# A change to a kernel

A Trainium2 kernel in raw Bass. Each change is traced through the code before it is run; then its result is given, and at the end why.

## The inputs

From the reference program:

~~~python
D_MODEL = 1024
BATCH = 1
SEQ = 128
DEPTH = 2
DEC_BATCH = 1
DEC_SEQ = 512
PAST_LEN = 128
GRID_W = 64
H_A = 4
DK_A = 128
DV_A = 128
CONV_K = 3
CHUNK = 64
H_B = 4
DQK_B = 64
DV_B = 2 * DQK_B
H_C = 8
NOPE_C = 128
ROPE_C = 64
V_C = 128
Q_LORA = 384
KV_LORA = 256
D_FF = 2816
N_EXPERTS = 8
TOP_K = 2
D_FF_EXPERT = 1408
ROPE_BASE = 10000.0
Q_BLOCK = 128
EPS = 1e-6
EVEN_IN_SIZES = (H_A * DK_A, H_A * DK_A, H_A * DV_A, H_A * DV_A, H_A, H_A, H_A, H_A,
                 H_B * 2 * DQK_B, H_B * 2 * DQK_B, H_B * DV_B)
EVEN_IN = sum(EVEN_IN_SIZES)
ODD_IN = Q_LORA + KV_LORA + ROPE_C
kernel_name = 'hybrid_deltanet_diffattn_mla_dit_step'
f32 = jnp.float32
~~~

The reference program's inputs, by name, type and shape:

~~~text
x_prompt: float32 [1, 128, 1024]
x_sample: float32 [1, 512, 1024]
state_delta: float32 [1, 1, 2, 4, 128, 128]
cache_diff_k: float32 [1, 1, 4, 128, 128]
cache_diff_v: float32 [1, 1, 4, 128, 128]
cache_mla_ckv: float32 [1, 1, 128, 256]
cache_mla_krope: float32 [1, 1, 128, 64]
c: float32 [1, 1024]
c_ctx: float32 [1024]
mod_w: float32 [2, 1024, 6144]
mod_b: float32 [2, 6144]
norm_mix: float32 [2, 1024]
norm_ffn: float32 [2, 1024]
final_norm: float32 [1024]
ev_w_in: float32 [1, 1024, 3600]
ev_conv_w: float32 [1, 3, 1536]
ev_a_log: float32 [1, 2, 4]
ev_dt_bias: float32 [1, 2, 4]
ev_onorm: float32 [1, 128]
ev_lambda: float32 [1, 4, 64]
ev_subln: float32 [1, 128]
ev_w_out: float32 [1, 1024, 1024]
ffn_w_gu: float32 [1, 1024, 5632]
ffn_w_down: float32 [1, 2816, 1024]
od_w_in: float32 [1, 1024, 704]
od_q_norm: float32 [1, 384]
od_kv_norm: float32 [1, 256]
od_w_uq: float32 [1, 384, 1536]
od_w_ukv: float32 [1, 256, 2048]
od_w_out: float32 [1, 1024, 1024]
moe_router: float32 [1, 1024, 8]
moe_w_gu: float32 [1, 8, 1024, 2816]
moe_w_down: float32 [1, 8, 1408, 1024]
~~~

## The kernel

This version passes the check below. Parts that the changes do not touch are left out, as marked.

~~~python
from contextlib import ExitStack
import numpy as np
import concourse.bass as bass
from concourse import mybir
ALU = mybir.AluOpType
ACT = mybir.ActivationFunctionType
AX = mybir.AxisListType
F32 = mybir.dt.float32
U32 = mybir.dt.uint32
P = 128
D = 1024
KD = D // P
SEQ, DEC_SEQ, PAST = 128, 512, 128
T = SEQ + DEC_SEQ
NT = T // P
HT = T // 2
TK = T + PAST
SEGS = ((0, SEQ, 0), (SEQ, T, 1))
H = 4
HC = 8
ROPE = 64
FC = 2816 // P
NE = 8
EC = 1408 // P
WS = 5
WB = 2048
LEVELS = 7
NEG = -30000.0
EPS = 1e-6
LAM_INIT = 0.8 - 0.6
LK = 11
C_ID, C_ONE, C_TRI, C_NEG, C_LVL, C_ROT = 0, 128, 256, 512, 768, 768 + LEVELS * 256
C_IOTA = C_ROT + 128
C_EPS = C_IOTA + 8
C_COLS = C_EPS + 1
S_NORM, S_MODB, S_CONV = 0, 40, 136
S_ONORM, S_SUBLN, S_QN, S_KVN, S_DTB, S_ALOG, S_C = 172, 173, 174, 177, 179, 187, 195
S_COLS = S_C + 16
class Ring:
    def __init__(self, slots):
        self.slots, self.used, self.stages = slots, [0] * slots, {}
    def plan(self, stage, each, turns=1):
        per = [(each - s + self.slots - 1) // self.slots for s in range(self.slots)]
        self.stages[stage] = (list(self.used), per, each, turns)
        self.used = [u + turns * p for u, p in zip(self.used, per)]
    def use(self, stage, j, turn=0):
        before, per, _, _ = self.stages[stage]
        s = j % self.slots
        return s, turn * per[s] + before[s] + j // self.slots
class Steps:
    def __init__(self, eng, sem):
        self.eng, self.sem, self.n, self.off = eng, sem, 0, 0
    def did(self, ins):
        ins.then_inc(self.sem, 1)
        self.n += 1
    def sync(self):
        self.eng.wait_ge(self.sem, self.n + self.off)
    def then(self, ins):
        self.did(ins)
        self.sync()
    def loop(self, turn, each):
        self.start, self.off = self.n, turn * each
    def end(self, each, turns):
        assert self.n - self.start == each, (self.n - self.start, each)
        self.n, self.off = self.start + each * turns, 0
def spread(ap, axis, n):
    v = ap.unsqueeze(axis)
    shape = list(v.shape)
    shape[axis] = n
    return v.broadcast_to(shape)
def attention_items(heads):
    return [(h, t) for h in range(heads) for t in range(NT)]
def attention_plan(heads, streams):
    items = attention_items(heads)
    plan = []
    for i in range(len(items) + 2):
        if i < len(items):
            plan += [("scores", i, s) for s in range(streams)]
        if 1 <= i <= len(items):
            plan.append(("turn", i - 1, 0))
        if i >= 2:
            plan.append(("values", i - 2, 0))
    return plan
def program(nc, I, O):
    with ExitStack() as ctx:
        def sb(name, shape, dt=F32):
            return ctx.enter_context(nc.sbuf_tensor(name, shape, dt))
        def sem(name):
            return ctx.enter_context(nc.semaphore(name))
        wring = sb("wring", [P, WS, WB])
        xT = sb("xT", [P, KD * T])
        hT = sb("hT", [P, KD, T])
        tmp = sb("tmp", [P, KD * T])
        arena = sb("arena", [P, 25600])
        cst = sb("cst", [P, C_COLS])
        cossin = sb("cossin", [P, 2, DEC_SEQ])
        wsm = sb("wsm", [P, S_COLS])
# ... lines 98 to 105 left out
        gates_sb = sb("gates_sb", [P, 5 * 16])
        dsm = sb("dsm", [P, 7, 2, NT, H])
        att = sb("att", [P, 16])
        osd = sb("osd", [P, NT * H])
        ps = ctx.enter_context(nc.psum_tensor("ps", [P, 4, 1024], F32))
        def pair(slot, n=HT):
            return ps[:, slot, :].rearrange("p (b n) -> p b n", b=2)[:, :, 0:n]
        ident, ones = cst[:, C_ID:C_ID + P], cst[:, C_ONE:C_ONE + P]
        tri = [cst[:, C_TRI + d * P:C_TRI + (d + 1) * P] for d in range(2)]
        rot = cst[:, C_ROT:C_ROT + P]
        iota8 = cst[:, C_IOTA:C_IOTA + 8]
        eps = cst[:, C_EPS:C_EPS + 1]
        cos, sin = cossin[:, 0, :], cossin[:, 1, :]
        def chunks(base, n, width):
            return arena[:, base:base + n * width].rearrange("p (n w) -> p n w", n=n)
        xc = xT[:, :].rearrange("p (k t) -> p k t", k=KD)
# ... lines 122 to 130 left out
        dE, dM, dC, dD, dT1 = (tmp[:, i * 1024:(i + 1) * 1024] for i in range(5))
        Sst = [hT[:, :, :].rearrange("p k t -> p (k t)")[:, i * 1024:(i + 1) * 1024] for i in range(2)]
        actT = chunks(0, FC, T)
        yacc = chunks(11 * T, NT, D)
        sg = tmp[:, 0:2 * T].rearrange("p (b t) -> p b t", b=2)
        qn, qr, kn, vC = chunks(0, HC, T), chunks(5120, 4, T), chunks(7680, HC, TK), chunks(13824, NT + 1, 1024)
        krT, ckv, cq = arena[:, 19968:19968 + TK], chunks(20736, 2, TK), chunks(22272, 3, T)
# ... lines 138 to 143 left out
        ps_full = [sem(f"ps_full{s}") for s in range(4)]
        ps_free = [sem(f"ps_free{s}") for s in range(4)]
# ... lines 146 to 156 left out
            sem(n) for n in ("gb_ready", "e_in", "e_out", "c_ready", "dt_ready"))
        s_zero, r_ready, vd_ready = sem("s_zero"), sem("r_ready"), sem("vd_ready")
        os_ready, od_ready, on_ready = sem("os_ready"), sem("od_ready"), sem("on_ready")
        top_ready, top_exp, yacc_zero = sem("top_ready"), sem("top_exp"), sem("yacc_zero")
        kv_out, state_out, mla_out, y_out = (sem(n) for n in ("kv_out", "state_out", "mla_out", "y_out"))
        R = Ring(4)
        plan_b, plan_c = attention_plan(H, 2), attention_plan(HC, 1)
        rope_order = [("P", 0)] + [x for c in range(1, 8) for x in (("P", c), ("R", c - 1))] + [("R", 7)]
        uq_order = [("P", 0)] + [x for c in range(1, 4) for x in (("P", c), ("R", c - 1))] + [("R", 3)]
        DL = 4 + 3 * (LEVELS - 1) - 1
        SCAN = [(0, 0), (1, 4), (2, 3), (3, 2), (4, 1)]
        for stage, each, turns in (
                ("lam", 2, 1), ("mod", 2, 12), ("norm0", 1, 1), ("qkv", 12, 1), ("z", 4, 1), ("gat", 1, 1),
                ("qk", 16, 1), ("vb", NT, 1), ("l2", 8, 1), ("att0", len(plan_b), 1), ("obn", H, 1),
                ("cum", 1, 1), ("tri", DL * NT, 1), ("scan", 5 * NT, 1), ("onrm", NT, 1), ("eo", 4, 2),
                ("norm1", 1, 1), ("fgu", 2 * EC, 2), ("fdn", 2, 4),
                ("norm2", 1, 1), ("oi", 7, 1), ("mlan", 2, 1), ("uqn", HC, 1), ("uqr", 8, 1), ("kn", HC, 1),
                ("vv", NT + 1, 1), ("att1", len(plan_c), 1), ("oo", 4, 2),
                ("norm3", 1, 1), ("rt", 1, 1), ("moe", 2 * EC + 6, NE), ("yt", KD, 1), ("norm4", 1, 1)):
            R.plan(stage, each, turns)
        def take(stage, j, turn=0):
            s, n = R.use(stage, j, turn)
            if not (isinstance(n, int) and n == 0):
                nc.tensor.wait_ge(ps_free[s], n)
            return s
        def full(eng, stage, j, turn=0):
            s, n = R.use(stage, j, turn)
            eng.wait_ge(ps_full[s], n + 1)
            return s
        def done(eng, stage, j, turn=0):
            s, n = R.use(stage, j, turn)
            eng.wait_ge(ps_free[s], n + 1)
        W = Ring(WS)
        loads = {
# ... lines 191 to 203 left out
            "vv": (I["w_ukv"][1:2], WB, 1, 1, lambda j: ("vv", NT)),
            "oo": (I["w_oo"], WB, 2, 2, lambda j: ("oo", 2 * j + 1)),
            "rt": (I["w_rt"], 64, 1, 1, lambda j: ("rt", 0)),
            "moe": (None, WB, EC + 6, NE, lambda j: ("moe", 2 * j + 1 if j < EC else 2 * EC + 3 * ((j - EC) // 3) + 2)),
        }
        history = [[] for _ in range(WS)]
        for stage, (_, _, each, turns, _) in loads.items():
            W.plan(stage, each, turns)
            for turn in range(turns):
                for j in range(each):
                    history[j % WS].append((stage, j, turn))
        def block(stage, j, turn=0):
            s, n = W.use(stage, j, turn)
            nc.tensor.wait_ge(w_full[s], 16 * (n + 1))
            return wring[:, s, :]
        def load(sync, stage, j, turn=0):
            dram, size, each, _, _ = loads[stage]
            s, n = W.use(stage, j, turn)
            if isinstance(turn, int):
                held = history[s][n - 1] if n else None
            elif j >= WS:
                held = (stage, j - WS, turn)
            else:
                held = (stage, max(i for i in range(each) if i % WS == s), turn - 1)
            if held:
                pstage, pj = loads[held[0]][4](held[1])
                full(sync, pstage, pj, held[2])
            if stage == "moe":
                if j < EC:
                    src = I["w_mgu"][bass.ds(turn * EC + j, 1), :, :]
                else:
                    half, part = (j - EC) // 3, (j - EC) % 3
                    size = 4 * 512 if part < 2 else 3 * 512
                    src = I["w_mdn"][bass.ds(turn * 2 + half, 1), :, part * WB:part * WB + size]
            else:
                src = dram[bass.ds(turn * each + j, 1), :, 0:size]
            sync.dma_start(wring[:, s, 0:size], src.rearrange("a p n -> p (a n)")).then_inc(w_full[s], 16)
        def load_stage(sync, stage):
            each, turns = loads[stage][2:4]
            ahead = min(WS, each)
            for j in range(ahead):
                load(sync, stage, j, 0)
            if turns > 1:
                with sync.Fori(0, turns - 1) as turn:
                    for j in range(ahead, each):
                        load(sync, stage, j, turn)
                    for j in range(ahead):
                        load(sync, stage, j, turn + 1)
            for j in range(ahead, each):
                load(sync, stage, j, turns - 1)
        def mm(out, lhsT, rhs, first, last):
            return nc.tensor.matmul(out, lhsT, rhs, start=first, stop=last)
        def pe_linear(stage, j, turn, weights, source, n=HT):
            s = take(stage, j, turn)
            out = pair(s, n)
            nk = len(weights)
            for half in range(2):
                for k in range(nk):
                    last = mm(out[:, half, :], weights[k], source(k, half * n, half * n + n), k == 0, k == nk - 1)
            last.then_inc(ps_full[s], 1)
            return s
        def from_h(k, a, b):
            return hT[:, k, a:b]
        def cols(w, nk, width, c):
            return [w[:, k * width + c * P:k * width + (c + 1) * P] for k in range(nk)]
        def pe_lam():
# ... lines 270 to 306 left out
        def act_norm(act, n, x_done):
            x_done(act)
            for k in range(KD):
                nc.scalar.activation(tc[:, k, :], xc[:, k, :], ACT.Square).then_inc(sq_ready, 1)
            s = full(act, f"norm{n}", 0)
            nc.scalar.activation(std[:, :].rearrange("p (b n) -> p b n", b=2), pair(s), ACT.Sqrt,
                                 bias=eps, scale=1.0 / D).then_inc(ps_free[s], 1)
            if n < 4:
                m = (0, 3, 6, 9)[n]
                if n == 0:
                    act.wait_ge(modA_ready, 1)
                for k in range(KD):
                    act.wait_ge(hs_ready, 8 * n + k + 1)
                    for a, b, c in SEGS:
                        last = nc.scalar.activation(hT[:, k, a:b], hT[:, k, a:b], ACT.Identity,
                                                    bias=modcol[:, m * 16 + 2 * k + c:m * 16 + 2 * k + c + 1])
                    last.then_inc(h_ready, 1)
# ... lines 324 to 331 left out
        def dve_norm(dve, st, n):
            done(dve, f"norm{n}", 0)
            st.then(nc.vector.reciprocal(std[:, :], std[:, :]))
            if n == 0:
                dve.wait_ge(modA_ready, 1)
            for k in range(KD):
                for a, b, c in (SEGS if n < 4 else ((0, T, 0),)):
                    A = modA[:, n, k, c:c + 1] if n < 4 else wsm[:, S_NORM + 32 + k:S_NORM + 33 + k]
                    last = nc.vector.scalar_tensor_tensor(hT[:, k, a:b], xc[:, k, a:b], A, std[:, a:b],
                                                          ALU.mult, ALU.mult)
                last.then_inc(hs_ready, 1)
# ... lines 343 to 441 left out
        def dve_rope(st, raw_in, dst, s, prompt=True):
# ... lines 443 to 514 left out
                        done(nc.tensor, stage, at[("turn", i, 0)])
# ... lines 516 to 582 left out
        TR = {n: i for i, n in enumerate(["tok", "gram", "grow", "C0"])}
# ... lines 584 to 645 left out
                    done(nc.tensor, "tri", prod(t, "C0" if lv == 1 else ("X", lv - 1)))
# ... lines 647 to 651 left out
                    done(nc.tensor, "tri", prod(t, ("T1", lv)))
                    if lv > 1:
                        done(nc.tensor, "tri", prod(t, ("XT", lv - 1)))
# ... lines 655 to 734 left out
        def pe_scan():
            nc.tensor.wait_ge(s_zero, 1)
            nc.tensor.wait_ge(state_in, 16)
            done(nc.tensor, "tri", prod(NT - 1, ("XT", LEVELS - 1)))
            for i, tiles in enumerate(SCAN):
                S = Sst[min(i, 1)]
# ... lines 741 to 768 left out
        def dve_scan(dve, st):
            dve.wait_ge(decay_out, 1)
            seen = set()
            for i, tiles in enumerate(SCAN):
                S = Sst[min(i, 1)]
# ... lines 774 to 840 left out
        def dve_residual(dve, stage, each, turns, gate):
            with dve.Fori(0, turns) as turn:
                for j in range(each):
                    s = full(dve, stage, j, turn)
                    c = turn * each + j
                    for a, b, at, grp in ((0, SEQ, 0, 0), (SEQ, HT, SEQ, 1), (HT, T, 512, 1)):
                        xs = xT[:, bass.ds(c * T + a, b - a)]
                        last = nc.vector.scalar_tensor_tensor(xs, ps[:, s, at:at + b - a],
                                                              modcol[:, bass.ds(c * 2 + (gate * 16 + grp), 1)], xs,
                                                              ALU.mult, ALU.add)
                    last.then_inc(ps_free[s], 1)
# ... lines 852 to 864 left out
        def act_gate(act, stage, j, turn):
            if j >= 2:
                done(act, stage, 2 * (j - 2) + 1, turn)
            else:
                done(act, stage, 2 * (EC - 1 - j) + 1, turn - 1)
            s = full(act, stage, 2 * j, turn)
            nc.scalar.activation(sg[:, j % 2, :].rearrange("p (b n) -> p b n", b=2), pair(s), ACT.Silu
                                 ).then_inc(ps_free[s], 1)
        def dve_up(dve, stage, j, turn, out):
            done(dve, stage, 2 * j, turn)
            s = full(dve, stage, 2 * j + 1, turn)
            nc.vector.tensor_tensor(out.rearrange("p (b n) -> p b n", b=2),
                                    sg[:, j % 2, :].rearrange("p (b n) -> p b n", b=2), pair(s), ALU.mult
                                    ).then_inc(ps_free[s], 1)
# ... lines 879 to 953 left out
            for t in range(NT + 1):
                s = full(dve, "vv", t)
                nc.vector.tensor_copy(vC[:, t, :], ps[:, s, :]).then_inc(ps_free[s], 1)
        rt = gates_sb[:, 0:NT * NE].rearrange("p (t e) -> p t e", e=NE)
        top = tmp[:, 2 * T:2 * T + NT * 8].rearrange("p (t e) -> p t e", e=8)
        topi = tmp[:, 2 * T + 64:2 * T + 64 + NT * 8].bitcast(U32).rearrange("p (t e) -> p t e", e=8)
        topf = tmp[:, 2 * T + 128:2 * T + 128 + NT * 8].rearrange("p (t e) -> p t e", e=8)
        tw = tmp[:, 2 * T + 192:2 * T + 192 + 3 * NT].rearrange("p (i t) -> p i t", i=3)
        oh = tmp[:, 2 * T + 256:2 * T + 256 + NT * NE].rearrange("p (t e) -> p t e", e=NE)
        def pe_router():
            nc.tensor.wait_ge(h_ready, 32)
            w, s = block("rt", 0), take("rt", 0)
            for t in range(NT):
                for k in range(KD):
                    last = mm(ps[:, s, t * NE:(t + 1) * NE], hT[:, k, t * P:(t + 1) * P], w[:, k * NE:(k + 1) * NE],
                              k == 0, k == KD - 1)
            last.then_inc(ps_full[s], 1)
        def dve_router(dve, st):
            nc.vector.memset(yacc, 0.0).then_inc(yacc_zero, 1)
            s = full(dve, "rt", 0)
            nc.vector.tensor_copy(gates_sb[:, 0:NT * NE], ps[:, s, 0:NT * NE]).then_inc(ps_free[s], 1)
            done(dve, "rt", 0)
            for t in range(NT):
                last = nc.vector.max(top[:, t, :], rt[:, t, :])
            st.then(last)
            for t in range(NT):
                st.then(nc.vector.max_index(topi[:, t, :], top[:, t, :], rt[:, t, :]))
            nc.vector.tensor_copy(topf, topi)
            nc.vector.tensor_tensor(tw[:, 0, :], top[:, :, 1], top[:, :, 0], ALU.subtract).then_inc(top_ready, 1)
            dve.wait_ge(top_exp, 1)
            st.then(nc.vector.tensor_scalar(tw[:, 1, :], tw[:, 0, :], 1.0, None, ALU.add))
            st.then(nc.vector.reciprocal(tw[:, 1, :], tw[:, 1, :]))
            st.then(nc.vector.tensor_tensor(tw[:, 2, :], tw[:, 0, :], tw[:, 1, :], ALU.mult))
            for t in range(NT):
                nc.vector.tensor_scalar(rt[:, t, :], iota8, topf[:, t, 0:1], tw[:, 1, t:t + 1], ALU.is_equal, ALU.mult)
                last = nc.vector.tensor_scalar(oh[:, t, :], iota8, topf[:, t, 1:2], tw[:, 2, t:t + 1],
                                               ALU.is_equal, ALU.mult)
            st.then(last)
            st.then(nc.vector.tensor_tensor(rt, rt, oh, ALU.add))
        def pe_moe():
            with nc.tensor.Fori(0, NE) as e:
                for j in range(EC):
                    w = block("moe", j, e)
                    for u in range(2):
                        pe_linear("moe", 2 * j + u, e, cols(w, KD, 256, u), from_h)
                done(nc.tensor, "moe", 2 * EC - 1, e)
                for half in range(2):
                    w = [block("moe", EC + 3 * half + i, e) for i in range(3)]
                    for q, tiles in enumerate(((0, 1), (2, 3), (4,))):
                        j = 2 * EC + 3 * half + q
                        s = take("moe", j, e)
                        for n, t in enumerate(tiles):
                            for k in range(EC):
                                last = mm(ps[:, s, n * 512:(n + 1) * 512], actT[:, k, t * P:(t + 1) * P],
                                          w[k // 4][:, (k % 4) * 512:(k % 4 + 1) * 512], k == 0, k == EC - 1)
                        last.then_inc(ps_full[s], 1)
        def dve_moe(dve):
            dve.wait_ge(yacc_zero, 1)
            with dve.Fori(0, NE) as e:
                for j in range(EC):
                    dve_up(dve, "moe", j, e, actT[:, j, :])
                for half in range(2):
                    for q, tiles in enumerate(((0, 1), (2, 3), (4,))):
                        s = full(dve, "moe", 2 * EC + 3 * half + q, e)
                        for n, t in enumerate(tiles):
                            y = yacc[:, t, half * 512:(half + 1) * 512]
                            last = nc.vector.scalar_tensor_tensor(
                                y, ps[:, s, n * 512:(n + 1) * 512], gates_sb[:, bass.ds(e + t * NE, 1)], y,
                                ALU.mult, ALU.add)
                        last.then_inc(ps_free[s], 1)
        def pe_moe_out():
            done(nc.tensor, "moe", 2 * EC + 5, NE - 1)
            for c in range(KD):
                s = take("yt", c)
                for t in range(NT):
                    last = nc.tensor.transpose(ps[:, s, t * P:(t + 1) * P], yacc[:, t, c * P:(c + 1) * P], ident)
                last.then_inc(ps_full[s], 1)
        def dve_moe_out(dve):
            for c in range(KD):
                s = full(dve, "yt", c)
                for a, b, grp in SEGS:
                    last = nc.vector.scalar_tensor_tensor(xc[:, c, a:b], ps[:, s, a:b],
                                                          modcol[:, 11 * 16 + 2 * c + grp:11 * 16 + 2 * c + grp + 1],
                                                          xc[:, c, a:b], ALU.mult, ALU.add)
                last.then_inc(ps_free[s], 1)
        block_ = ctx.enter_context(nc.Block())
        @block_.sync
        def _(sync):
            sync.dma_start(wsm[:, :], I["wsm"]).then_inc(consts_in, 16)
            sync.dma_start(cst[:, :], I["cst"]).then_inc(consts_in, 16)
            sync.dma_start(lam_in[:, :], I["lam"]).then_inc(consts_in, 16)
            sync.dma_start(cossin[:, :, :], I["cossin"]).then_inc(consts_in, 16)
            for stage in loads:
                load_stage(sync, stage)
                if stage == "mod":
                    sync.dma_start(xT[:, :], I["x"]).then_inc(x_in, 16)
            sync.wait_ge(hs_ready, 8 * 5)
            sync.dma_start(O["y"], hT[:, :, :].rearrange("p k t -> p (k t)")).then_inc(y_out, 16)
            sync.wait_ge(y_out, 16)
        @block_.gpsimd
        def _(pool):
            pool.dma_start(kT[:, :, T:TK], I["ck"]).then_inc(caches_in, 16)
            pool.dma_start(vB[:, NT, :], I["cv"]).then_inc(caches_in, 16)
            done(pool, "qk", 15)
            pool.dma_start(O["dk"], kT[:, :, 0:SEQ]).then_inc(kv_out, 16)
            done(pool, "vb", 0)
            pool.dma_start(O["dv"], vB[:, 0, :]).then_inc(kv_out, 16)
            full(pool, "vb", NT - 1)
            pool.dma_start(Sst[1], I["state"]).then_inc(state_in, 16)
            pool_delta(pool)
            done(pool, "scan", 4)
            pool.dma_start(O["state"], Sst[0]).then_inc(state_out, 16)
            full(pool, "fdn", 1, 3)
            pool.dma_start(ckv[:, :, T:TK], I["cckv"]).then_inc(mla_caches_in, 16)
            pool.dma_start(krT[:, T:TK], I["ckr"]).then_inc(mla_caches_in, 16)
            done(pool, "oi", 6)
            pool.dma_start(O["kr"], krT[0:ROPE, 0:SEQ]).then_inc(mla_out, 16)
            pool.wait_ge(cn_out, 14)
            pool.dma_start(O["ckv"], ckv[:, :, 0:SEQ]).then_inc(mla_out, 16)
            pool.wait_ge(kv_out, 32)
            pool.wait_ge(state_out, 16)
            pool.wait_ge(mla_out, 32)
        @block_.scalar
        def _(act):
            act.wait_ge(consts_in, 16 * 4)
            nc.scalar.activation(csilu[:, :], wsm[:, S_C:S_C + 16], ACT.Silu).then_inc(csilu_ready, 1)
            for i in range(2):
                s = full(act, "lam", i)
                nc.scalar.activation(lam_e[:, i:i + 1], ps[:, s, 0:1], ACT.Exp).then_inc(ps_free[s], 1)
            act_norm(act, 0, lambda a: (a.wait_ge(x_in, 16), full(a, "mod", 1, 11)))
            act_even_in(act)
            act.wait_ge(qkv_ready, 12)
            act_colnorm(act, "l2", l2_groups, 0, [1.0] * 8)
            att0[2](act)
            done(act, "att0", len(plan_b) - 1)
            act.wait_ge(cn_out, 8)
            act_colnorm(act, "obn", obn_groups, 8, [1 / P] * H)
            act_delta(act)
            act_onorm(act)
            act_norm(act, 1, lambda a: done(a, "eo", 3, 1))
            with act.Fori(0, 2) as turn:
                for j in range(EC):
                    act_gate(act, "fgu", j, turn)
            act_norm(act, 2, lambda a: done(a, "fdn", 1, 3))
            act_odd_in(act)
            act_odd_qkv(act)
            att1[2](act)
            act_norm(act, 3, lambda a: done(a, "oo", 3, 1))
            act.wait_ge(top_ready, 1)
            nc.scalar.activation(tw[:, 0, :], tw[:, 0, :], ACT.Exp).then_inc(top_exp, 1)
            with act.Fori(0, NE) as e:
                for j in range(EC):
                    act_gate(act, "moe", j, e)
            act_norm(act, 4, lambda a: done(a, "yt", KD - 1))
        @block_.vector
        def _(dve):
# ... lines 1110 to 1143 left out
            dve_residual(dve, "oo", 4, 2, 8)
            dve_norm(dve, st, 3)
            dve_router(dve, st)
            dve_moe(dve)
            dve_moe_out(dve)
            dve_norm(dve, st, 4)
        @block_.tensor
        def _(pe):
            pe_lam()
            pe_mod()
            pe_norm(0)
            pe_even_in()
            pe_colnorm("l2", l2_groups, 0)
            pe.wait_ge(caches_in, 32)
            att0[0]()
            pe_colnorm("obn", obn_groups, 8)
            pe_delta()
            pe_scan()
            pe_onorm()
            done(pe, "onrm", NT - 1)
            pe.wait_ge(cn_out, 12)
            pe_out("eo")
            pe_norm(1)
            pe_ffn()
            pe_norm(2)
            pe_odd_in()
            pe_odd_qkv()
            done(pe, "vv", NT)
            done(pe, "uqr", 7)
            att1[0]()
            done(pe, "att1", len(plan_c) - 1)
            pe_out("oo")
            pe_norm(3)
            pe_router()
            pe_moe()
            pe_moe_out()
            pe_norm(4)
def kernel(**inputs):
# ... lines 1182 to 1195 left out
    ident = _np.eye(P)
    before = (i[:, None] <= i[None, :]).astype(_np.float64)
# ... lines 1198 to 1208 left out
            rot[b + j, b + 16 + j] = 1.0
    table = _np.concatenate(
        [ident, _np.ones((P, P)), *masks, *[_np.where(m > 0, 0.0, NEG) for m in masks], *levels, rot,
         _np.broadcast_to(_np.arange(8.0), (P, 8)), _np.full((P, 1), EPS)], axis=1).astype(_np.float32)
    half = ROPE // 2
    inv = (_np.float32(10000.0) ** (-_np.arange(0, half, 2, dtype=_np.float32) / _np.float32(half))).astype(_np.float32)
    tokens = _np.arange(DEC_SEQ)
# ... lines 1216 to 1261 left out
    I = {n[3:]: nc.dram_tensor(n, a.shape, F32, kind="ExternalInput").ap() for n, a in arrays.items()}
    O = {n: nc.dram_tensor(f"out_{n}", s, F32, kind="ExternalOutput").ap() for n, s in outs.items()}
# ... lines 1264 to 1275 left out
~~~

## The check

Each version is built for the chip and then run in the instruction-level simulator with its race detector on. The run must end, and the outputs must be finite and agree with the reference within bounds. A version can fail by a data race, a semaphore race, a deadlock, NaN or inf, wrong values, a read of memory that it has not written, or a refusal by the build. The simulator fills memory that was never written with NaN and refuses most reads of bytes that still belong to an earlier tile.

## Change 1, to the kernel above

~~~diff
--- before.py
+++ after.py
@@ -7,6 +7,8 @@
 AX = mybir.AxisListType
 F32 = mybir.dt.float32
 U32 = mybir.dt.uint32
+I32 = mybir.dt.int32
+F32R = mybir.dt.float32r
 P = 128
 D = 1024
 KD = D // P
@@ -28,10 +30,11 @@
 NEG = -30000.0
 EPS = 1e-6
 LAM_INIT = 0.8 - 0.6
+ITEMS = (2 * T + NE * (P - 1)) // P
 LK = 11
 C_ID, C_ONE, C_TRI, C_NEG, C_LVL, C_ROT = 0, 128, 256, 512, 768, 768 + LEVELS * 256
 C_IOTA = C_ROT + 128
-C_EPS = C_IOTA + 8
+C_EPS = C_IOTA + P
 C_COLS = C_EPS + 1
 S_NORM, S_MODB, S_CONV = 0, 40, 136
 S_ONORM, S_SUBLN, S_QN, S_KVN, S_DTB, S_ALOG, S_C = 172, 173, 174, 177, 179, 187, 195
@@ -91,7 +94,10 @@
         xT = sb("xT", [P, KD * T])
         hT = sb("hT", [P, KD, T])
         tmp = sb("tmp", [P, KD * T])
-        arena = sb("arena", [P, 25600])
+        with ExitStack() as mixers:
+            arena = mixers.enter_context(nc.sbuf_tensor("arena", [P, 25600], F32))
+        expf = sb("expf", [P, 8576])
+        expr = sb("expr", [P, 13568], F32R)
         cst = sb("cst", [P, C_COLS])
         cossin = sb("cossin", [P, 2, DEC_SEQ])
         wsm = sb("wsm", [P, S_COLS])
@@ -107,13 +113,17 @@
         dsm = sb("dsm", [P, 7, 2, NT, H])
         att = sb("att", [P, 16])
         osd = sb("osd", [P, NT * H])
+        item_expert = sb("item_expert", [1, ITEMS + 1], I32)
+        slot_of = sb("slot_of", [P, 2, NT])
+        tokw = sb("tokw", [P, 2, NT])
+        inw = sb("inw", [P, 3, NT])
         ps = ctx.enter_context(nc.psum_tensor("ps", [P, 4, 1024], F32))
         def pair(slot, n=HT):
             return ps[:, slot, :].rearrange("p (b n) -> p b n", b=2)[:, :, 0:n]
         ident, ones = cst[:, C_ID:C_ID + P], cst[:, C_ONE:C_ONE + P]
         tri = [cst[:, C_TRI + d * P:C_TRI + (d + 1) * P] for d in range(2)]
         rot = cst[:, C_ROT:C_ROT + P]
-        iota8 = cst[:, C_IOTA:C_IOTA + 8]
+        iota = cst[:, C_IOTA:C_IOTA + P]
         eps = cst[:, C_EPS:C_EPS + 1]
         cos, sin = cossin[:, 0, :], cossin[:, 1, :]
         def chunks(base, n, width):
@@ -131,7 +141,13 @@
         dE, dM, dC, dD, dT1 = (tmp[:, i * 1024:(i + 1) * 1024] for i in range(5))
         Sst = [hT[:, :, :].rearrange("p k t -> p (k t)")[:, i * 1024:(i + 1) * 1024] for i in range(2)]
         actT = chunks(0, FC, T)
-        yacc = chunks(11 * T, NT, D)
+        yacc = expf[:, 0:NT * D].rearrange("p (t n) -> p t n", t=NT)
+        xs, xe = expf[:, 5120:6144], expf[:, 6144:7168]
+        actE = expf[:, 7168:8576].rearrange("p (k s) -> p k s", k=EC)
+        hhi, hlo = (expr[:, i * 5120:(i + 1) * 5120].rearrange("p (t n) -> p t n", t=NT) for i in range(2))
+        sel = expr[:, 10240:10880].rearrange("p (t s) -> p t s", t=NT)
+        selT = expr[:, 10880:11520]
+        yhi, ylo = expr[:, 11520:12544], expr[:, 12544:13568]
         sg = tmp[:, 0:2 * T].rearrange("p (b t) -> p b t", b=2)
         qn, qr, kn, vC = chunks(0, HC, T), chunks(5120, 4, T), chunks(7680, HC, TK), chunks(13824, NT + 1, 1024)
         krT, ckv, cq = arena[:, 19968:19968 + TK], chunks(20736, 2, TK), chunks(22272, 3, T)
@@ -157,7 +173,9 @@
             sem(n) for n in ("gb_ready", "e_in", "e_out", "c_ready", "dt_ready"))
         s_zero, r_ready, vd_ready = sem("s_zero"), sem("r_ready"), sem("vd_ready")
         os_ready, od_ready, on_ready = sem("os_ready"), sem("od_ready"), sem("on_ready")
-        top_ready, top_exp, yacc_zero = sem("top_ready"), sem("top_exp"), sem("yacc_zero")
+        top_ready, top_exp, exp_zero = sem("top_ready"), sem("top_exp"), sem("exp_zero")
+        hhi_ready, oh_ready, items_ready, sel_ready, yhi_ready, silu_ready = (
+            sem(n) for n in ("hhi_ready", "oh_ready", "items_ready", "sel_ready", "yhi_ready", "silu_ready"))
         kv_out, state_out, mla_out, y_out = (sem(n) for n in ("kv_out", "state_out", "mla_out", "y_out"))
         R = Ring(4)
         plan_b, plan_c = attention_plan(H, 2), attention_plan(HC, 1)
@@ -165,6 +183,8 @@
         uq_order = [("P", 0)] + [x for c in range(1, 4) for x in (("P", c), ("R", c - 1))] + [("R", 3)]
         DL = 4 + 3 * (LEVELS - 1) - 1
         SCAN = [(0, 0), (1, 4), (2, 3), (3, 2), (4, 1)]
+        ITEM = (["gu0", "gu1"] + [f"sc{t}" for t in range(NT)] + ["turnP"] + [f"gu{j}" for j in range(2, EC)]
+                + ["gather", "dn0", "turnX", "dn1"])
         for stage, each, turns in (
                 ("lam", 2, 1), ("mod", 2, 12), ("norm0", 1, 1), ("qkv", 12, 1), ("z", 4, 1), ("gat", 1, 1),
                 ("qk", 16, 1), ("vb", NT, 1), ("l2", 8, 1), ("att0", len(plan_b), 1), ("obn", H, 1),
@@ -172,7 +192,8 @@
                 ("norm1", 1, 1), ("fgu", 2 * EC, 2), ("fdn", 2, 4),
                 ("norm2", 1, 1), ("oi", 7, 1), ("mlan", 2, 1), ("uqn", HC, 1), ("uqr", 8, 1), ("kn", HC, 1),
                 ("vv", NT + 1, 1), ("att1", len(plan_c), 1), ("oo", 4, 2),
-                ("norm3", 1, 1), ("rt", 1, 1), ("moe", 2 * EC + 6, NE), ("yt", KD, 1), ("norm4", 1, 1)):
+                ("norm3", 1, 1), ("rt", 1, 1), ("ht", NT, 1), ("cnt", 1, 1), ("moe0", 2, 1),
+                ("moe", len(ITEM), ITEMS), ("moe1", NT, 1), ("yt", KD, 1), ("norm4", 1, 1)):
             R.plan(stage, each, turns)
         def take(stage, j, turn=0):
             s, n = R.use(stage, j, turn)
@@ -204,7 +225,7 @@
             "vv": (I["w_ukv"][1:2], WB, 1, 1, lambda j: ("vv", NT)),
             "oo": (I["w_oo"], WB, 2, 2, lambda j: ("oo", 2 * j + 1)),
             "rt": (I["w_rt"], 64, 1, 1, lambda j: ("rt", 0)),
-            "moe": (None, WB, EC + 6, NE, lambda j: ("moe", 2 * j + 1 if j < EC else 2 * EC + 3 * ((j - EC) // 3) + 2)),
+            "moe": (None, WB, EC + 6, ITEMS, lambda j: ("moe", ITEM.index(f"gu{j}" if j < EC else f"dn{(j - EC) // 3}"))),
         }
         history = [[] for _ in range(WS)]
         for stage, (_, _, each, turns, _) in loads.items():
@@ -216,7 +237,7 @@
             s, n = W.use(stage, j, turn)
             nc.tensor.wait_ge(w_full[s], 16 * (n + 1))
             return wring[:, s, :]
-        def load(sync, stage, j, turn=0):
+        def load(sync, stage, j, turn=0, expert=0):
             dram, size, each, _, _ = loads[stage]
             s, n = W.use(stage, j, turn)
             if isinstance(turn, int):
@@ -230,27 +251,36 @@
                 full(sync, pstage, pj, held[2])
             if stage == "moe":
                 if j < EC:
-                    src = I["w_mgu"][bass.ds(turn * EC + j, 1), :, :]
+                    src = I["w_mgu"][bass.ds(expert * EC + j, 1), :, :]
                 else:
                     half, part = (j - EC) // 3, (j - EC) % 3
                     size = 4 * 512 if part < 2 else 3 * 512
-                    src = I["w_mdn"][bass.ds(turn * 2 + half, 1), :, part * WB:part * WB + size]
+                    src = I["w_mdn"][bass.ds(expert * 2 + half, 1), :, part * WB:part * WB + size]
             else:
                 src = dram[bass.ds(turn * each + j, 1), :, 0:size]
             sync.dma_start(wring[:, s, 0:size], src.rearrange("a p n -> p (a n)")).then_inc(w_full[s], 16)
         def load_stage(sync, stage):
             each, turns = loads[stage][2:4]
             ahead = min(WS, each)
+            who = expert_of if stage == "moe" else lambda sync, turn: 0
+            e = who(sync, 0)
             for j in range(ahead):
-                load(sync, stage, j, 0)
+                load(sync, stage, j, 0, e)
             if turns > 1:
                 with sync.Fori(0, turns - 1) as turn:
+                    e = who(sync, turn)
                     for j in range(ahead, each):
-                        load(sync, stage, j, turn)
+                        load(sync, stage, j, turn, e)
+                    e = who(sync, turn + 1)
                     for j in range(ahead):
-                        load(sync, stage, j, turn + 1)
+                        load(sync, stage, j, turn + 1, e)
+            e = who(sync, turns - 1)
             for j in range(ahead, each):
-                load(sync, stage, j, turns - 1)
+                load(sync, stage, j, turns - 1, e)
+        def expert_of(sync, item):
+            if isinstance(item, int) and item == 0:
+                sync.wait_ge(items_ready, 1)
+            return sync.value_load(item_expert[0:1, bass.ds(item, 1)], min_val=0, max_val=NE - 1)
         def mm(out, lhsT, rhs, first, last):
             return nc.tensor.matmul(out, lhsT, rhs, start=first, stop=last)
         def pe_linear(stage, j, turn, weights, source, n=HT):
@@ -954,12 +984,17 @@
             for t in range(NT + 1):
                 s = full(dve, "vv", t)
                 nc.vector.tensor_copy(vC[:, t, :], ps[:, s, :]).then_inc(ps_free[s], 1)
+        def rows8(k, n=NE):
+            return tmp[:, 2 * T + 64 * k:2 * T + 64 * k + NT * n].rearrange("p (t e) -> p t e", e=n)
         rt = gates_sb[:, 0:NT * NE].rearrange("p (t e) -> p t e", e=NE)
-        top = tmp[:, 2 * T:2 * T + NT * 8].rearrange("p (t e) -> p t e", e=8)
-        topi = tmp[:, 2 * T + 64:2 * T + 64 + NT * 8].bitcast(U32).rearrange("p (t e) -> p t e", e=8)
-        topf = tmp[:, 2 * T + 128:2 * T + 128 + NT * 8].rearrange("p (t e) -> p t e", e=8)
-        tw = tmp[:, 2 * T + 192:2 * T + 192 + 3 * NT].rearrange("p (i t) -> p i t", i=3)
-        oh = tmp[:, 2 * T + 256:2 * T + 256 + NT * NE].rearrange("p (t e) -> p t e", e=NE)
+        top, topi, topf, oh1, oh2, oh, pos, prd = (rows8(k) for k in range(8))
+        topi = topi.bitcast(U32)
+        tw = tmp[:, 2 * T + 512:2 * T + 512 + NT]
+        cnt, tiles_e, last_e, first_e = (tmp[:, 2 * T + 528 + 8 * i:2 * T + 536 + 8 * i] for i in range(4))
+        cmp = tmp[:, 2 * T + 576:2 * T + 576 + (ITEMS + 1) * NE].rearrange("p (i e) -> p i e", e=NE)
+        sgE = tmp[:, 0:2 * P].rearrange("p (b s) -> p b s", b=2)
+        sel1 = tmp[:, T:2 * T].rearrange("p (t s) -> p t s", t=NT)
+        whof = tmp[:, 2 * T + 800:2 * T + 800 + ITEMS + 1]
         def pe_router():
             nc.tensor.wait_ge(h_ready, 32)
             w, s = block("rt", 0), take("rt", 0)
@@ -968,8 +1003,23 @@
                     last = mm(ps[:, s, t * NE:(t + 1) * NE], hT[:, k, t * P:(t + 1) * P], w[:, k * NE:(k + 1) * NE],
                               k == 0, k == KD - 1)
             last.then_inc(ps_full[s], 1)
+            for t in range(NT):
+                s = take("ht", t)
+                for k in range(KD):
+                    last = nc.tensor.transpose(ps[:, s, k * P:(k + 1) * P], hT[:, k, t * P:(t + 1) * P], ident)
+                last.then_inc(ps_full[s], 1)
+            nc.tensor.wait_ge(oh_ready, 1)
+            s = take("cnt", 0)
+            for t in range(NT):
+                for u in range(t + 1):
+                    mm(ps[:, s, t * NE:(t + 1) * NE], tri[0] if u == t else ones, oh[:, u, :], u == 0, u == t)
+            for u in range(NT):
+                last = mm(ps[:, s, NT * NE:(NT + 1) * NE], ones, oh[:, u, :], u == 0, u == NT - 1)
+            last.then_inc(ps_full[s], 1)
         def dve_router(dve, st):
-            nc.vector.memset(yacc, 0.0).then_inc(yacc_zero, 1)
+            nc.vector.memset(yacc, 0.0)
+            nc.vector.memset(expr[:, 10880:13568].bitcast(F32), 0.0)
+            nc.vector.memset(inw[:, :, :], 0.0).then_inc(exp_zero, 1)
             s = full(dve, "rt", 0)
             nc.vector.tensor_copy(gates_sb[:, 0:NT * NE], ps[:, s, 0:NT * NE]).then_inc(ps_free[s], 1)
             done(dve, "rt", 0)
@@ -979,50 +1029,174 @@
             for t in range(NT):
                 st.then(nc.vector.max_index(topi[:, t, :], top[:, t, :], rt[:, t, :]))
             nc.vector.tensor_copy(topf, topi)
-            nc.vector.tensor_tensor(tw[:, 0, :], top[:, :, 1], top[:, :, 0], ALU.subtract).then_inc(top_ready, 1)
+            nc.vector.tensor_tensor(tw, top[:, :, 1], top[:, :, 0], ALU.subtract).then_inc(top_ready, 1)
+            dve.wait_ge(top_ready, 1)
+            for t in range(NT):
+                for i, o in enumerate((oh1, oh2)):
+                    last = nc.vector.tensor_scalar(o[:, t, :], iota[:, 0:NE], topf[:, t, i:i + 1], None, ALU.is_equal)
+            st.then(last)
+            nc.vector.tensor_tensor(oh, oh1, oh2, ALU.add).then_inc(oh_ready, 1)
             dve.wait_ge(top_exp, 1)
-            st.then(nc.vector.tensor_scalar(tw[:, 1, :], tw[:, 0, :], 1.0, None, ALU.add))
-            st.then(nc.vector.reciprocal(tw[:, 1, :], tw[:, 1, :]))
-            st.then(nc.vector.tensor_tensor(tw[:, 2, :], tw[:, 0, :], tw[:, 1, :], ALU.mult))
-            for t in range(NT):
-                nc.vector.tensor_scalar(rt[:, t, :], iota8, topf[:, t, 0:1], tw[:, 1, t:t + 1], ALU.is_equal, ALU.mult)
-                last = nc.vector.tensor_scalar(oh[:, t, :], iota8, topf[:, t, 1:2], tw[:, 2, t:t + 1],
-                                               ALU.is_equal, ALU.mult)
+            st.then(nc.vector.tensor_scalar(tokw[:, 1, :], tw, 1.0, None, ALU.add))
+            st.then(nc.vector.reciprocal(tokw[:, 0, :], tokw[:, 1, :]))
+            st.then(nc.vector.tensor_tensor(tokw[:, 1, :], tw, tokw[:, 0, :], ALU.mult))
+            for t in range(NT):
+                dve.wait_ge(hhi_ready, t + 1)
+                s, _ = R.use("ht", t)
+                nc.vector.tensor_tensor(hlo[:, t, :], ps[:, s, :], hhi[:, t, :].bitcast(F32), ALU.subtract
+                                        ).then_inc(ps_free[s], 1)
+            s = full(dve, "cnt", 0)
+            nc.vector.tensor_copy(pos, ps[:, s, 0:NT * NE].rearrange("p (t e) -> p t e", e=NE))
+            nc.vector.tensor_copy(cnt, ps[:, s, NT * NE:(NT + 1) * NE]).then_inc(ps_free[s], 1)
+            done(dve, "cnt", 0)
+            st.then(nc.vector.tensor_scalar(tiles_e, cnt, 0.0, None, ALU.is_gt))
+            for m in range(1, NT):
+                st.then(nc.vector.scalar_tensor_tensor(tiles_e, cnt, float(m * P), tiles_e, ALU.is_gt, ALU.add))
+            st.then(nc.vector.tensor_tensor_scan(last_e, ones[:, 0:NE], tiles_e, 0.0, ALU.mult, ALU.add))
+            nc.vector.tensor_tensor(cmp, spread(last_e, 1, ITEMS + 1), spread(iota[:, 0:ITEMS + 1], 2, NE), ALU.is_le)
+            st.then(nc.vector.tensor_tensor(first_e, last_e, tiles_e, ALU.subtract))
+            nc.vector.tensor_reduce(whof, cmp, AX.X, ALU.add)
+            st.then(nc.vector.tensor_scalar(first_e, first_e, float(P), -1.0, ALU.mult, ALU.add))
+            st.then(nc.vector.tensor_scalar(whof, whof, float(NE - 1), None, ALU.min))
+            nc.vector.tensor_copy(item_expert[0:1, :], whof[0:1, :]).then_inc(items_ready, 1)
+            st.then(nc.vector.tensor_tensor(pos, pos, spread(first_e, 1, NT), ALU.add))
+            for i, o in enumerate((oh1, oh2)):
+                st.then(nc.vector.tensor_tensor(prd, pos, o, ALU.mult))
+                st.then(nc.vector.tensor_reduce(slot_of[:, i, :], prd, AX.X, ALU.add))
+            dve_select(st)
+        def dve_select(st):
+            for t in range(NT):
+                last = nc.vector.tensor_scalar(sel1[:, t, :], iota, slot_of[:, 0, t:t + 1], None, ALU.is_equal)
             st.then(last)
-            st.then(nc.vector.tensor_tensor(rt, rt, oh, ALU.add))
+            for t in range(NT):
+                last = nc.vector.scalar_tensor_tensor(sel[:, t, :], iota, slot_of[:, 1, t:t + 1], sel1[:, t, :],
+                                                      ALU.is_equal, ALU.add)
+            last.then_inc(sel_ready, 1)
+        def pe_gather(stage, i, turn, item):
+            nc.tensor.wait_ge(sel_ready, item + 1)
+            s = take(stage, i, turn)
+            for half in range(2):
+                c = slice(half * 512, (half + 1) * 512)
+                for t in range(NT):
+                    for part, x in enumerate((hhi, hlo)):
+                        last = mm(ps[:, s, c], sel[:, t, :], x[:, t, c], t == 0 and part == 0,
+                                  t == NT - 1 and part == 1)
+            last.then_inc(ps_full[s], 1)
+        def pe_turn_rows(stage, i, turn, src):
+            done(nc.tensor, stage, src, turn)
+            s = take(stage, i, turn)
+            for k in range(KD):
+                last = nc.tensor.transpose(ps[:, s, k * P:(k + 1) * P], xs[:, k * P:(k + 1) * P], ident)
+            last.then_inc(ps_full[s], 1)
+        def pe_scatter(stage, base, turn):
+            for t in range(NT):
+                s = take(stage, base + t, turn)
+                for half in range(2):
+                    c = slice(half * 512, (half + 1) * 512)
+                    for part, y in enumerate((yhi, ylo)):
+                        last = mm(ps[:, s, c], selT[:, t * P:(t + 1) * P], y[:, c], part == 0, part == 1)
+                last.then_inc(ps_full[s], 1)
         def pe_moe():
-            with nc.tensor.Fori(0, NE) as e:
+            done(nc.tensor, "ht", NT - 1)
+            nc.tensor.wait_ge(exp_zero, 1)
+            pe_gather("moe0", 0, 0, 0)
+            pe_turn_rows("moe0", 1, 0, 0)
+            done(nc.tensor, "moe0", 1)
+            at = ITEM.index
+            with nc.tensor.Fori(0, ITEMS) as i:
                 for j in range(EC):
-                    w = block("moe", j, e)
+                    if j == 0:
+                        done(nc.tensor, "moe", at("turnX"), i - 1)
+                    if j == 2:
+                        for what in ("dn0", "dn1", "turnP"):
+                            done(nc.tensor, "moe", at(what), i - 1)
+                        pe_scatter("moe", at("sc0"), i)
+                        s = take("moe", at("turnP"), i)
+                        for t in range(NT):
+                            last = nc.tensor.transpose(ps[:, s, t * P:(t + 1) * P], sel[:, t, :].bitcast(F32), ident)
+                        last.then_inc(ps_full[s], 1)
+                    w, s = block("moe", j, i), take("moe", at(f"gu{j}"), i)
                     for u in range(2):
-                        pe_linear("moe", 2 * j + u, e, cols(w, KD, 256, u), from_h)
-                done(nc.tensor, "moe", 2 * EC - 1, e)
+                        for k in range(KD):
+                            last = mm(ps[:, s, u * 512:u * 512 + P], w[:, k * 256 + u * P:k * 256 + (u + 1) * P],
+                                      xe[:, k * P:(k + 1) * P], k == 0, k == KD - 1)
+                    last.then_inc(ps_full[s], 1)
+                pe_gather("moe", at("gather"), i, i + 1)
                 for half in range(2):
-                    w = [block("moe", EC + 3 * half + i, e) for i in range(3)]
-                    for q, tiles in enumerate(((0, 1), (2, 3), (4,))):
-                        j = 2 * EC + 3 * half + q
-                        s = take("moe", j, e)
-                        for n, t in enumerate(tiles):
-                            for k in range(EC):
-                                last = mm(ps[:, s, n * 512:(n + 1) * 512], actT[:, k, t * P:(t + 1) * P],
-                                          w[k // 4][:, (k % 4) * 512:(k % 4 + 1) * 512], k == 0, k == EC - 1)
-                        last.then_inc(ps_full[s], 1)
-        def dve_moe(dve):
-            dve.wait_ge(yacc_zero, 1)
-            with dve.Fori(0, NE) as e:
+                    if half == 0:
+                        done(nc.tensor, "moe", at(f"gu{EC - 1}"), i)
+                    else:
+                        pe_turn_rows("moe", at("turnX"), i, at("gather"))
+                    w = [block("moe", EC + 3 * half + n, i) for n in range(3)]
+                    s = take("moe", at(f"dn{half}"), i)
+                    for k in range(EC):
+                        last = mm(ps[:, s, 0:512], actE[:, k, :], w[k // 4][:, (k % 4) * 512:(k % 4 + 1) * 512],
+                                  k == 0, k == EC - 1)
+                    last.then_inc(ps_full[s], 1)
+            for half in range(2):
+                done(nc.tensor, "moe", at(f"dn{half}"), ITEMS - 1)
+            done(nc.tensor, "moe", at("turnP"), ITEMS - 1)
+            pe_scatter("moe1", 0, 0)
+        def act_moe(act):
+            at = ITEM.index
+            for t in range(NT):
+                s = full(act, "ht", t)
+                nc.scalar.activation(hhi[:, t, :], ps[:, s, :], ACT.Copy).then_inc(hhi_ready, 1)
+            s = full(act, "moe0", 0)
+            nc.scalar.activation(xs, ps[:, s, :], ACT.Copy).then_inc(ps_free[s], 1)
+            s = full(act, "moe0", 1)
+            nc.scalar.activation(xe, ps[:, s, :], ACT.Copy).then_inc(ps_free[s], 1)
+            with act.Fori(0, ITEMS) as i:
                 for j in range(EC):
-                    dve_up(dve, "moe", j, e, actT[:, j, :])
+                    done(act, "moe", at(f"gu{j - 2 if j >= 2 else EC - 1 - j}"), i if j >= 2 else i - 1)
+                    s = full(act, "moe", at(f"gu{j}"), i)
+                    nc.scalar.activation(sgE[:, j % 2, :], ps[:, s, 0:P], ACT.Silu).then_inc(silu_ready, 1)
+                s = full(act, "moe", at("gather"), i)
+                nc.scalar.activation(xs, ps[:, s, :], ACT.Copy).then_inc(ps_free[s], 1)
+                s = full(act, "moe", at("dn0"), i)
+                nc.scalar.activation(yhi[:, 0:512], ps[:, s, 0:512], ACT.Copy).then_inc(yhi_ready, 1)
+                s = full(act, "moe", at("turnX"), i)
+                nc.scalar.activation(xe, ps[:, s, :], ACT.Copy).then_inc(ps_free[s], 1)
+                s = full(act, "moe", at("dn1"), i)
+                nc.scalar.activation(yhi[:, 512:1024], ps[:, s, 0:512], ACT.Copy).then_inc(yhi_ready, 1)
+        def dve_scattered(stage, j, turn, t):
+            s = full(nc.vector, stage, j, turn)
+            nc.vector.scalar_tensor_tensor(yacc[:, t, :], ps[:, s, :], inw[:, 0, t:t + 1], yacc[:, t, :],
+                                           ALU.mult, ALU.add).then_inc(ps_free[s], 1)
+        def dve_moe(dve, st):
+            at = ITEM.index
+            dve.wait_ge(exp_zero, 1)
+            with dve.Fori(0, ITEMS) as i:
+                st.loop(i, 5)
+                for j in range(EC):
+                    if j == 2:
+                        for t in range(NT):
+                            dve_scattered("moe", at(f"sc{t}"), i, t)
+                        s = full(dve, "moe", at("turnP"), i)
+                        nc.vector.tensor_copy(selT, ps[:, s, 0:T]).then_inc(ps_free[s], 1)
+                        done(dve, "moe", at(f"sc{NT - 1}"), i)
+                        w2 = inw[:, 1:3, :]
+                        st.then(nc.vector.tensor_scalar(w2, slot_of[:, :, :], 0.0, None, ALU.is_ge))
+                        st.then(nc.vector.scalar_tensor_tensor(w2, slot_of[:, :, :], float(P), w2, ALU.is_lt, ALU.mult))
+                        st.then(nc.vector.tensor_tensor(w2, w2, tokw[:, :, :], ALU.mult))
+                        nc.vector.tensor_scalar(slot_of[:, :, :], slot_of[:, :, :], float(-P), None, ALU.add)
+                        st.then(nc.vector.tensor_tensor(inw[:, 0, :], inw[:, 1, :], inw[:, 2, :], ALU.add))
+                        dve_select(st)
+                    dve.wait_ge(silu_ready, i * EC + (j + 1))
+                    s, _ = R.use("moe", at(f"gu{j}"), i)
+                    nc.vector.tensor_tensor(actE[:, j, :], sgE[:, j % 2, :], ps[:, s, 512:512 + P], ALU.mult
+                                            ).then_inc(ps_free[s], 1)
                 for half in range(2):
-                    for q, tiles in enumerate(((0, 1), (2, 3), (4,))):
-                        s = full(dve, "moe", 2 * EC + 3 * half + q, e)
-                        for n, t in enumerate(tiles):
-                            y = yacc[:, t, half * 512:(half + 1) * 512]
-                            last = nc.vector.scalar_tensor_tensor(
-                                y, ps[:, s, n * 512:(n + 1) * 512], gates_sb[:, bass.ds(e + t * NE, 1)], y,
-                                ALU.mult, ALU.add)
-                        last.then_inc(ps_free[s], 1)
+                    dve.wait_ge(yhi_ready, i * 2 + (half + 1))
+                    s, _ = R.use("moe", at(f"dn{half}"), i)
+                    c = slice(half * 512, (half + 1) * 512)
+                    nc.vector.tensor_tensor(ylo[:, c], ps[:, s, 0:512], yhi[:, c].bitcast(F32), ALU.subtract
+                                            ).then_inc(ps_free[s], 1)
+            st.end(5, ITEMS)
+            for t in range(NT):
+                dve_scattered("moe1", t, 0, t)
         def pe_moe_out():
-            done(nc.tensor, "moe", 2 * EC + 5, NE - 1)
+            done(nc.tensor, "moe1", NT - 1)
             for c in range(KD):
                 s = take("yt", c)
                 for t in range(NT):
@@ -1100,10 +1274,8 @@
             att1[2](act)
             act_norm(act, 3, lambda a: done(a, "oo", 3, 1))
             act.wait_ge(top_ready, 1)
-            nc.scalar.activation(tw[:, 0, :], tw[:, 0, :], ACT.Exp).then_inc(top_exp, 1)
-            with act.Fori(0, NE) as e:
-                for j in range(EC):
-                    act_gate(act, "moe", j, e)
+            nc.scalar.activation(tw, tw, ACT.Exp).then_inc(top_exp, 1)
+            act_moe(act)
             act_norm(act, 4, lambda a: done(a, "yt", KD - 1))
         @block_.vector
         def _(dve):
@@ -1144,7 +1316,7 @@
             dve_residual(dve, "oo", 4, 2, 8)
             dve_norm(dve, st, 3)
             dve_router(dve, st)
-            dve_moe(dve)
+            dve_moe(dve, st)
             dve_moe_out(dve)
             dve_norm(dve, st, 4)
         @block_.tensor
@@ -1209,7 +1381,7 @@
             rot[b + j, b + 16 + j] = 1.0
     table = _np.concatenate(
         [ident, _np.ones((P, P)), *masks, *[_np.where(m > 0, 0.0, NEG) for m in masks], *levels, rot,
-         _np.broadcast_to(_np.arange(8.0), (P, 8)), _np.full((P, 1), EPS)], axis=1).astype(_np.float32)
+         _np.broadcast_to(_np.arange(float(P)), (P, P)), _np.full((P, 1), EPS)], axis=1).astype(_np.float32)
     half = ROPE // 2
     inv = (_np.float32(10000.0) ** (-_np.arange(0, half, 2, dtype=_np.float32) / _np.float32(half))).astype(_np.float32)
     tokens = _np.arange(DEC_SEQ)
~~~

### Trace

1. The hunks, in order.
- `I32`, `F32R`; `ITEMS` = (1280 + 1016) // 128 = 17; the iota grows to 128 columns, `C_COLS` = 2817.
- `arena` is allocated inside `with ExitStack() as mixers` and released at once; `expf` [P, 8576] and `expr` [P, 13568] F32R follow, then `cst`, `cossin`, `wsm` and the rest.
- New small tensors `item_expert`, `slot_of`, `tokw`, `inw`; `iota` replaces `iota8`.
- `yacc`, `xs`, `xe`, `actE` are views of `expf`; `hhi`, `hlo`, `sel`, `selT`, `yhi`, `ylo` of `expr`.
- New semaphores `exp_zero`, `hhi_ready`, `oh_ready`, `items_ready`, `sel_ready`, `yhi_ready`, `silu_ready`.
- `ITEM` has 21 entries; ring stages `ht`, `cnt`, `moe0`, `moe` (21 × 17), `moe1`.
- Weight loads take the expert from `value_load(item_expert...)`.
- New `tmp` views; router, gather, scatter and MoE loops on PE, ACT and DVE are rewritten.
- The host table carries the wider iota.

2. Where do `expf` and `expr` lie? Before `arena`: `wring` 40960 + `xT`, `hT`, `tmp` 3 × 20480 = 102400 B. `arena` is 102400 B and ends at 204800. The passing kernel adds `cst` 10788 and `cossin` 4096, giving 219684. That exceeds the ≈208 KiB which the Trainium skill's "SBUF — State Buffer" calls usable, so the real bound here is at most the 224 KiB active, 229376. The new tensors need 22144 × 4 = 88576 B, and at most 24576 B lie above `arena`. They fit only in the released `arena` bytes: `expf` at arena columns 0..8575, `expr` at 8576..22143.

3. What takes the rest of the released space? `arena` has 25600 columns and the pair covers 22144. That leaves 3456 columns (13824 B) free when `cst = sb("cst", [P, C_COLS])` is allocated. `cst` needs 11268 B and is next in line, so it lands on arena columns 22144..24960, with `cossin` behind it. The exact placement rule is not printed; the free gap and the order of allocation are. No padding line fills that gap.

4. Is that part of `arena` still used? `ckv = chunks(20736, 2, TK)`: chunk 1 starts at 21504, and its columns T..TK are 22144..22271. That is `cst[:, 0:128]`, `ident`. The pool line `dma_start(ckv[:, :, T:TK], I["cckv"])` writes over it. `cq = chunks(22272, 3, T)` spans 22272..24191, which is `cst[:, 128:2048]`: `ones`, `tri`, the masks and part of the levels. `cst` is loaded once, by `sync.dma_start(cst[:, :], I["cst"])`, and never again.

5. Order of those accesses. The `cckv` DMA follows `full(pool, "fdn", 1, 3)`, so PE's earlier reads of `ident` have completed. `cq` belongs to the odd layer, after `pe_norm(2)`. Later reads under the name `cst` are printed: `transpose(..., hT[...], ident)` and `tri[0] if u == t else ones` in `pe_router`, and `ones[:, 0:NE]` in the DVE scan. These read bytes last written as `arena`, which the simulator refuses. Earlier readers (`mlan` norm, attention turns, `pe_norm(3)`) and the even-layer layout of `arena` are left out; they could only bring the failure forward.

6. Does the aliasing of `expr` race with older traffic? `memset(expr[:, 10880:13568]...)` covers arena columns 19456..22143. Pool's stores read `krT[0:ROPE, 0:SEQ]` (19968..20095) and `ckv[:, :, 0:SEQ]` (20736..20863, 21504..21631), completing on `mla_out`. The only printed wait on `mla_out` is pool's own at its end. The old `yacc` (7040..12159) did not touch these columns. This is an unordered write against a DMA read, met at the start of `dve_router`, after the odd layer and before the printed reads of step 5. Part of the vector program is left out. Any odd-layer read of `ones` or `ident` precedes it.

7. First writes of the new names. `yacc`, `selT`, `yhi`, `ylo`, `inw` are zeroed before `exp_zero`, which PE and DVE wait for. `hhi` and `hlo` are written per tile and PE waits `done("ht", 4)`. `sel` is behind `sel_ready`. `xs`, `xe` come from `moe0`; `actE` is behind `done(gu10, i)`. `cmp` ends at offset 720, below `whof` at 800. Each has a writer ahead of its reader.

8. PSUM ring. With 21 entries `per` = [6, 5, 5, 5]. Indices: gu0 0, gu1 1, sc0..4 2..6, turnP 7, gu2..10 8..16, gather 17, dn0 18, turnX 19, dn1 20. At i = 0, `done(turnX, -1)` waits before[3] − 5 + 4 + 1 = before[3]; `done(dn1, -1)` waits before[0] − 6 + 5 + 1 = before[0]; both are met by earlier stages. sc2 on slot 0 needs gu0 freed, which DVE does before its j = 2 block. gu0 of trip i + 1 needs dn1 of trip i freed, DVE's last instruction of trip i. Each use gets one `ps_free` increment. ACT and DVE read a shared slot in turn through `silu_ready`, `yhi_ready`, `hhi_ready`, so no bank has two readers at once.

9. Counters. `sel_ready` is 1 after the router and i + 2 after trip i; the gather of item i + 1 waits i + 2, up to 18 at i = 16. `silu_ready` reaches 187, `yhi_ready` 34. `st.then` occurs 4 + 1 = 5 times a trip, matching `st.end(5, ITEMS)`. `sel` is rewritten after `full(turnP, i)`, `selT` after the five `dve_scattered` waits, `xe` after `full(turnX, i)`, `yhi` after `full(dn0, i)`. ACT's `sgE` parity: j = 0 waits gu10, j = 1 waits gu9 of the trip before; both match.

10. Weight ring. 17 blocks on 5 slots. Block 15 (slot 0) waits gu10, block 16 (slot 1) waits dn0, both ahead of dn1's need. Sync waits `items_ready`, which depends on `rt` and `cnt`, not on MoE weights, so no cycle forms.

11. `cnt` stage: six groups share one bank, each closed before the next `start`, in disjoint columns, so cleared bits cost nothing. On whether ACT, DVE or an F32 `memset` view may feed float32r matmul operands, the Trainium skill does not say; a build refusal there stays possible, as does one for using a released tensor.

12. Weighing. The MoE schedule closes on counts, slots and first writes. The allocation does not: `cst` falls into the 13824 B tail of `arena`, which `ckv` and `cq` overwrite in the odd layer, and `cst` is read afterwards on every schedule. The race of step 6 is second: it needs the run to get through the odd layer with `ones` and `ident` overwritten. A race from the unprinted even layer or a build refusal could come sooner but is not shown. The forecast is a refused read of `cst` bytes that hold `arena` data.

Verdict before the run: it reads memory that it has not written, or goes out of bounds (chance of passing: 6 in 100).

### Result

The version read memory that it had not written, or went out of bounds.

~~~text
RuntimeError: Attempt to read data for sbuf tensor cst (id: 13) accessed memory that's potentially conflicting with
  - arena (line 98, 
~~~

## Trying a fix

Steps 3 to 5 found it: the message, cut after "line 98,", names a read of `cst` (id 13) conflicting with `arena`. A repair must hold the 3456-column tail. Filling it keeps the aliasing and moves every later tensor out. Step 6's race is mended too: DVE waits for `mla_out`.

~~~diff
--- before.py
+++ after.py
@@ -99,4 +99,5 @@
         expf = sb("expf", [P, 8576])
         expr = sb("expr", [P, 13568], F32R)
+        sb("arena_tail", [P, 25600 - 8576 - 13568])
         cst = sb("cst", [P, C_COLS])
         cossin = sb("cossin", [P, 2, DEC_SEQ])
@@ -1019,4 +1020,5 @@
         def dve_router(dve, st):
             nc.vector.memset(yacc, 0.0)
+            dve.wait_ge(mla_out, 32)
             nc.vector.memset(expr[:, 10880:13568].bitcast(F32), 0.0)
             nc.vector.memset(inw[:, :, :], 0.0).then_inc(exp_zero, 1)
~~~

`expf`, `expr` and the filler take 8576 + 13568 + 3456 = 25600 columns, so `cst` starts where `arena` ended. Both `mla_out` stores depend only on earlier odd-layer work, so the added wait forms no cycle. The new risk is space: against the passing kernel `cst` grows by 480 B and the four small tensors add 212 B, and the left-out tensors hide the spare room. A later fault in the rewritten MoE may also show, but its counts close. Chance of passing: 77 in 100.

The patched version passed the check.

The run confirms that the filler ends the refused read of `cst`; the patched version was not run on a chip. This cures the fault and gives up 13824 B of the released space. "A repair must hold the 3456-column tail" is too strong: allocating `cst` and the other long-lived tensors before `arena` is another place to mend. No run tested the `mla_out` wait alone, so its need is unproven; it holds the router behind pool's stores.

## Why change 1 failed

The rule, borne out by the refusal and by the passing run: a tensor allocated after `arena` is released may share its bytes, so any gap that the overlays leave is open to the next allocation. In the old kernel `arena` stayed allocated, so `cst` lay above it. The chip case was not run: with `cst` at the first free byte, `ident` and `ones` would hold `ckv` and `cq` data and are never reloaded.

The trace in hindsight. Steps 3 and 4 decided it and hold. Step 3 rested on an unprinted placement rule; step 5 on left-out readers, so the first refused read remains unnamed. Step 6 rested on a partly left-out vector program, and no run shows its race. It considered only the DVE memset: ACT also writes `yhi` (arena 20096..21119), which covers the stored `ckv` columns 20736..20863. The patched version's one wait on DVE orders that write too, since PE's first gather waits for `exp_zero` and ACT writes `yhi` only after it. ACT's `hhi` (8576..13695) and DVE's `hlo` and `sel` (13696..19455) lie below `krT` at 19968. The build accepted the float32r operands and the released tensor, settling step 11.

To carry over. When a raw Bass change releases an SBUF tensor whose views stay in use so that new tensors can overlay it, subtract the overlay sizes from the released size and see which later allocations fall, whole or in part, into the remainder. Then check every view and pending DMA store of the released tensor against the new occupants.
